# A change to a kernel

A Trainium2 kernel in raw Bass. Each change is traced through the code before it is run; then its result is given, and at the end why.

## The inputs

From the reference program:

~~~python
D_MODEL = 1024
BATCH = 1
SEQ = 512
DEPTH = 2
DEC_BATCH = 8
DEC_SEQ = 8
PAST_LEN = 1024
PAGE_SIZE = 128
N_A = DEPTH // 2
N_B = DEPTH - N_A
D_RNN = D_MODEL
LRU_BW = 256
LRU_BLOCKS = D_RNN // LRU_BW
CONV_W = 4
LRU_C = 8.0
HEAD_DIM = 64
N_HEADS = D_MODEL // HEAD_DIM
N_KV = max(1, N_HEADS // 8)
GROUP = N_HEADS // N_KV
WINDOW = 128
D_FF = ((8 * D_MODEL // 3 + 127) // 128) * 128
EPS = 1e-6
NEG = -1e30
kernel_name = 'yoco_hawk_swa_sink_alibi_decoder'
_drawn_inputs = setup_inputs
def setup_inputs(seed: int = 0) -> dict:
    key = jax.random.key(seed)
    ks = iter(jax.random.split(key, 40))
    f32 = jnp.float32
    def nrm(shape, scale):
        return jax.random.normal(next(ks), shape, f32) * scale
    win_buf = min(WINDOW, PAST_LEN)
    a0 = jax.random.uniform(next(ks), (N_A, D_RNN), f32, 0.9, 0.999)
    s0 = a0 ** (1.0 / LRU_C)
    lam = jnp.log(s0) - jnp.log1p(-s0)
    return {
        'x_prompt': nrm((BATCH, SEQ, D_MODEL), 1.0),
        'x_sample': nrm((DEC_BATCH, DEC_SEQ, D_MODEL), 1.0),
        'state_rg_h': nrm((N_A, DEC_BATCH, D_RNN), 0.5),
        'state_rg_conv': nrm((N_A, DEC_BATCH, CONV_W - 1, D_RNN), 1.0),
        'cache_k': nrm((DEC_BATCH, win_buf, N_KV, HEAD_DIM), 1.0),
        'cache_v': nrm((DEC_BATCH, win_buf, N_KV, HEAD_DIM), 1.0),
        'ffn1_norm': 1.0 + nrm((DEPTH, D_MODEL), 0.01),
        'ffn1_w_gu': nrm((DEPTH, D_MODEL, 2 * D_FF), D_MODEL ** -0.5),
        'ffn1_w_down': nrm((DEPTH, D_FF, D_MODEL), D_FF ** -0.5),
        'mix_norm': 1.0 + nrm((DEPTH, D_MODEL), 0.01),
        'ffn2_norm': 1.0 + nrm((DEPTH, D_MODEL), 0.01),
        'ffn2_w_gu': nrm((DEPTH, D_MODEL, 2 * D_FF), D_MODEL ** -0.5),
        'ffn2_w_down': nrm((DEPTH, D_FF, D_MODEL), D_FF ** -0.5),
        'rg_w_in': nrm((N_A, D_MODEL, 2 * D_RNN), D_MODEL ** -0.5),
        'rg_conv_w': nrm((N_A, CONV_W, D_RNN), CONV_W ** -0.5),
        'rg_conv_b': nrm((N_A, D_RNN), 0.01),
        'rg_w_a': nrm((N_A, LRU_BLOCKS, LRU_BW, LRU_BW), LRU_BW ** -0.5),
        'rg_b_a': nrm((N_A, D_RNN), 0.01),
        'rg_w_x': nrm((N_A, LRU_BLOCKS, LRU_BW, LRU_BW), LRU_BW ** -0.5),
        'rg_b_x': nrm((N_A, D_RNN), 0.01),
        'rg_lambda': lam,
        'rg_w_out': nrm((N_A, D_RNN, D_MODEL), D_RNN ** -0.5),
        'kv_norm': 1.0 + nrm((D_MODEL,), 0.01),
        'w_kv': nrm((D_MODEL, 2 * N_KV * HEAD_DIM), D_MODEL ** -0.5),
        'attn_w_q': nrm((N_B, D_MODEL, N_HEADS * HEAD_DIM), D_MODEL ** -0.5),
        'attn_sinks': nrm((N_B, N_HEADS), 1.0),
        'attn_w_o': nrm((N_B, N_HEADS * HEAD_DIM, D_MODEL), (N_HEADS * HEAD_DIM) ** -0.5),
        'final_norm': 1.0 + nrm((D_MODEL,), 0.01),
    }
def setup_inputs(seed=0):
    import zlib
    import numpy as np
    out = dict(_drawn_inputs(seed))
    spreads = {}
    factors = {'ffn1_norm': 8.0,
     'mix_norm': 16.37,
     'ffn2_norm': 27.992,
     'rg_b_a': 40.622,
     'rg_b_x': 35.471,
     'kv_norm': 127.086,
     'final_norm': 200.0,
     'rg_conv_b': 4.651,
     'attn_sinks': 64.0}
    for name, (base, spread) in spreads.items():
        noise = np.random.default_rng([zlib.crc32(name.encode()), seed]).standard_normal(out[name].shape)
        drawn = base * np.exp(spread * noise) if base else spread * noise
        out[name] = __import__('jax').numpy.asarray(drawn.astype(out[name].dtype))
    for name, factor in factors.items():
        out[name] = (out[name] * factor).astype(out[name].dtype)
    return out
~~~

## The kernel

This version passes the check below. Parts that the changes do not touch are left out, as marked.

~~~python
from contextlib import ExitStack
import concourse.bass as bass
from concourse import mybir
F32 = mybir.dt.float32
F32R = mybir.dt.float32r
ALU = mybir.AluOpType
ACT = mybir.ActivationFunctionType
AX_X = mybir.AxisListType.X
P = 128
D_MODEL, SEQ, DEC_BATCH, DEC_SEQ = 1024, 512, 8, 8
NS = DEC_BATCH * DEC_SEQ
NT = SEQ + NS
HT = NT // 2
KD = D_MODEL // P
FT = 22
HF = FT // 2
CONV_W = 4
HEAD_DIM, N_HEADS, N_KV = 64, 16, 2
WINDOW = 128
NBLK = SEQ // WINDOW
NKEY = WINDOW + NS
EPS = 1e-6
PRE = CONV_W - 1
# ... lines 24 to 36 left out
CHUNKS = ((0, 8), (8, 16), (16, 22))
# ... lines 38 to 76 left out
def build(nc, A):
# ... lines 78 to 90 left out
    with ExitStack() as ctx:
        def sb(name, shape, dt=F32):
            return ctx.enter_context(nc.sbuf_tensor(name, shape, dt))
        def sem(name):
            return ctx.enter_context(nc.semaphore(name))
# ... lines 96 to 98 left out
        with ExitStack() as plain:
            xs_hi_f, xs_lo_f, act_hi_f, act_lo_f, gw_f = (
                plain.enter_context(nc.sbuf_tensor(name + "_f", [P, n], F32)) for name, n in SHARED)
# ... lines 102 to 107 left out
        rstd = sb("rstd", [P, NT])
        ssum = sb("ssum", [P, NT])
        sq = sb("sq", [P, 2, NT])
        std = sq[:, 0, :]
        params = sb("params_sb", [P, N_VEC, KD])
        ones = sb("ones_sb", [P, P])
        ident = sb("ident_sb", [P, P])
        eps = sb("eps_sb", [P, 1])
        sinks = sb("sinks_sb", [P, N_HEADS + 1])
        TW = 8 * HT
        temp = sb("temp", [P, TW])
        KW = 1792
        keep = sb("keep", [P, KW])
        ps = ctx.enter_context(nc.psum_tensor("ps", [P, 8, 512], F32))
# ... lines 122 to 198 left out
        dve_evac = sem("dve_evac")
# ... lines 200 to 205 left out
        stat_sum = sem("stat_sum")
        std_made = sem("std_made")
        rstd_made = sem("rstd_made")
# ... lines 209 to 277 left out
        exp_made = sem("exp_made")
        prob_ready = sem("prob_ready")
        prob_turned = sem("prob_turned")
        pt_ready = sem("pt_ready")
        pv_done = sem("pv_done")
        o_hi_made = sem("o_hi_made")
        att_ready = sem("att_ready")
# ... lines 285 to 296 stand in the diff
        def evac(j):
            return dve_done[j + 1]
        def slot_free(pe, j):
            if j < 2:
                return
            if j - 2 in act_jobs:
                pe.wait_ge(act_evac, 4 * (j - 1 - dve_done[j - 1]))
            else:
                pe.wait_ge(dve_evac, dve_done[j - 1])
# ... lines 306 to 313 left out
        def std_raw(j):
            if j in kv_jobs:
                return (act_hi_f, act_lo_f)[j - base["kv"]][:, 6 * NT:6 * NT + D_MODEL]
            at = BW * STD_BLOCK[slot_of[j]]
            return raw[:, at:at + KT[j] * P]
        def xb(s, p, first, n=1):
            at = p * X_BLOCKS + first
            return s[:, at * HT:(at + n) * HT].rearrange("p (b n) -> p b n", b=n)
        def xs_at(s, k):
            return s[:, k * NT:(k + 1) * NT]
        def act_tile(a, k):
            return a[:, k * NT:(k + 1) * NT]
# ... lines 326 to 329 left out
        EVEN = ((0, HT), (HT, HT))
# ... lines 331 to 334 left out
        def ps2(slot, n=HT):
            return ps[:, 2 * slot:2 * slot + 2, 0:n]
        def two(ap, n=2):
            return ap.rearrange("p (a n) -> p a n", a=n)
# ... lines 339 to 341 left out
        def sample_cols(a):
            return a[:, 0:KD * NT].rearrange("p (m n) -> p m n", m=KD)[:, :, SEQ:NT].rearrange(
                "p m (b t) -> p m b t", b=DEC_BATCH)
        sample_o = ps[:, 4:6, :].rearrange("p a n -> p (a n)").rearrange("p (b n) -> p b n", b=DEC_BATCH)
# ... lines 346 to 350 left out
        def pairs_of(f, c):
            u0, u1 = CHUNKS[c]
            return FT * f + u0, FT * f + u1, base["dn", f, c]
        block = ctx.enter_context(nc.Block())
        @block.sync
        def _(sp):
            def load_pair(g):
                f, u = divmod(g, FT)
                gate_row, up_row = (A["w_gu"][2 * FT * f + 2 * u + i] for i in range(2))
# ... lines 360 to 362 left out
            def pair(g, g0, c0):
# ... lines 364 to 366 left out
                elif c0 > 0:
                    a, b = run_of[c0 - 1]
                    last = max(j for j in range(a, b) if slot_of[j] // 2 == g % 2 and j not in kv_jobs)
                    sp.wait_ge(lo_made, last + 1)
# ... lines 371 to 384 left out
            def ffn(f):
                for c in range(len(CHUNKS)):
# ... lines 387 to 414 left out
            for half in range(2):
                t = slice(HT * half, HT * (half + 1))
                for first, last in (Y_STORES, [(m, m + 1) for m in Y_ORDER])[half]:
                    if first < Y_DVE:
                        sp.wait_ge(y_out, Y_DVE * half + last)
                    else:
                        sp.wait_ge(y_out_pool, (KD - Y_DVE) * half + last - Y_DVE)
                    sp.dma_start(A["yT"][first:last, :, t].rearrange("m p n -> p m n"),
                                 x[:, first:last, t]).then_inc(stored, 16)
# ... lines 424 to 426 left out
        def _(pe):
# ... lines 428 to 475 left out
            def first_pair(f, g, c0, stat):
# ... lines 477 to 480 left out
                if c0 > 0:
                    pe.wait_ge(dve_evac, evac(c0 - 2))
# ... lines 483 to 488 left out
                def p5(i, p):
                    if i == 0:
                        if c0 > 0:
                            pe.wait_ge(dve_evac, evac(c0 - 1))
# ... lines 493 to 516 left out
            def pair(g, g0, c0, middle=None):
                a = bank_a(g)
                pe.wait_ge(a_lo_made, g + 1)
                if g == 2 * FT + 1:
                    pe.wait_ge(dve_evac, evac(base["kv"]))
                if g - g0 >= 2:
                    pe.wait_ge(hid_made, g - 1)
                elif g == g0:
                    pe.wait_ge(dve_evac, evac(c0 - 2))
# ... lines 526 to 531 left out
                if g == g0:
                    pe.wait_ge(dve_evac, evac(c0 - 1))
# ... lines 534 to 536 left out
            def first_stats(i):
# ... lines 538 to 543 left out
                if i == 3:
                    ins.then_inc(stat_sum, 1)
            def stats(s):
# ... lines 547 to 550 left out
                ins.then_inc(stat_sum, 1)
            def turn_values():
                pe.wait_ge(dve_evac, evac(base["kv"] + 1))
# ... lines 554 to 556 left out
                nc.tensor.transpose(ps[0:NS, 7, 0:P], v_t[:, SEQ:NT], ident[:, :]).then_inc(v_turned, 1)
# ... lines 558 to 576 left out
            def recurrent():
# ... lines 578 to 588 left out
                for n in range(KD // 2):
# ... lines 590 to 596 left out
                    if n == 0:
                        pe.wait_ge(std_made, 2)
# ... lines 599 to 632 left out
            def key_value():
                j = base["kv"]
                job(j, 2, KD, hid_tile, w=0, ready=lambda k: (xs_ready, KD + k + 1))
                pe.wait_ge(std_made, 4)
                job(j + 1, 3, KD, hid_tile, w=1)
            def attention():
                def scores(h):
# ... lines 640 to 643 left out
                    elif h == 0:
                        pe.wait_ge(std_made, 5)
                        pe.wait_ge(k_dup_made, 1)
                    pe.wait_ge(dve_evac, evac(base["q"] + (m if h != 1 else KD - 2)))
# ... lines 648 to 664 left out
                def values(h):
                    m, p, g = h // 2, 64 * (h % 2), h // 8
                    pe.wait_ge(pt_ready, h + 1)
                    if h == 0:
                        pe.wait_ge(dve_evac, evac(base["q"] + KD - 1))
                    if h % 2 == 0 and m >= 2:
                        pe.wait_ge(att_ready, m - 1)
                    for b in range(NBLK):
                        for t in ([0] if b == 0 else [2 * b - 1, 2 * b]):
                            kb = b if t == 2 * b else b - 1
                            ins = nc.tensor.matmul(ps[p:p + 64, 2 + m % 2, b * P:(b + 1) * P],
# ... lines 676 to 717 left out
            def sample_scores(s):
                for g in range(N_KV):
# ... lines 720 to 728 left out
                    for b in range(4 * s, 4 * s + 4):
                        bank, c = (4, 0)[g] + b // 2, (b % 2) * NKEY
                        q = q_s[r, b, :]
                        nc.tensor.matmul(ps[r, bank, c:c + WINDOW], q, kc[r, b, :], start=True, stop=True)
                        ins = nc.tensor.matmul(ps[r, bank, c + WINDOW:c + NKEY], q, kdup[r, g, SEQ:NT],
                                               start=True, stop=True)
                    ins.then_inc(sample_scored, 1)
            def turn_sample(s):
                pe.wait_ge(sample_prob, s + 1)
                for b in range(4 * s, 4 * s + 4):
                    c = (b % 4) * P
                    nc.tensor.transpose(ps[:, 4 + 2 * s, c:c + P], s_s[:, b, 0:WINDOW], ident[:, :])
                    ins = nc.tensor.transpose(ps[0:NS, 5 + 2 * s, c:c + P], s_s[:, b, WINDOW:NKEY], ident[:, :])
                ins.then_inc(sample_turned, 1)
            def half_job(j, c, tiles=range(KD)):
                for k in tiles:
                    hi, lo = hid_tile(k)
                    for n, (a, b) in enumerate(((w_hi, hi), (w_hi, lo), (w_lo, hi))):
                        ins = nc.tensor.matmul(ps[:, 2 * (j % 2) + c, 0:HT], wv(a, j % 2, k), halves(b, HT * c, HT),
# ... lines 748 to 755 left out
                ins.then_inc(sample_pv, 1)
            ffn(0, 0)
            recurrent()
            recurrent_out()
            ffn(1, 2)
            ffn(2, 3)
# ... lines 762 to 775 stand in the diff
                if c in kv_jobs:
                    act.wait_ge(kv_landed, 32)
                else:
                    act.wait_ge(raw_landed[slot_of[c]], landed_at[c])
                if c >= 2:
                    act.wait_ge(job_done, c - 1)
                nc.scalar.activation(w_hi[:, c % 2, 0:KT[c] * P], std_raw(c), ACT.Copy).then_inc(hi_made, 1)
# ... lines 783 to 785 left out
            def hi_a(g):
# ... lines 787 to 789 left out
                nc.scalar.activation(gv(g_hi, A11, 2), pair_raw(g, R_A11, 2), ACT.Copy).then_inc(a_hi_made, 1)
            def hi_a22(g):
                if g:
                    act.wait_ge(p4_done, g)
                nc.scalar.activation(gv(g_hi, A22), pair_raw(g, R_A22), ACT.Copy).then_inc(a22_hi_made, 1)
            def hi_x12(g):
# ... lines 796 to 798 left out
                nc.scalar.activation(gv(g_hi, X1, 2), pair_raw(g, R_X1, 2, 3), ACT.Copy).then_inc(x12_hi_made, 1)
            def hi_x43(g):
# ... lines 801 to 803 left out
                nc.scalar.activation(gv(g_hi, X4, 2), pair_raw(g, R_A21, 2, 3), ACT.Copy).then_inc(x43_hi_made, 1)
            def snap_v2(g):
# ... lines 806 to 808 left out
                nc.scalar.activation(s7, ps[:, bank_a(g), 0:HT], ACT.Copy).then_inc(snapv2_made, 1)
# ... lines 810 to 812 left out
            def hid_hi(g, tile, c0):
# ... lines 814 to 816 left out
                nc.scalar.activation(act_tile(act_hi, tile), y, ACT.Copy).then_inc(hid_hi_made, 1)
            def snap_1(g):
# ... lines 819 to 821 left out
                nc.scalar.activation(s1, ps[:, bank_a(g), 0:HT], ACT.Copy).then_inc(snap1_made, 1)
            def snap_5(g):
# ... lines 824 to 826 left out
                nc.scalar.activation(s5, ps[:, bank_a(g) + 2, 0:HT], ACT.Copy).then_inc(snap5_made, 1)
            def snap_v1(g):
                act.wait_ge(p6_done, g + 1)
                nc.scalar.activation(s2, ps[:, bank_a(g), 0:HT], ACT.Copy).then_inc(snapv1_made, 1)
# ... lines 831 to 850 left out
            def kv_hi(n):
# ... lines 852 to 855 left out
                nc.scalar.activation(act_tile(act_hi, n), x[:, n, :], ACT.Copy,
                                     scale=params[:, MIX_GAIN[1], n:n + 1]).then_inc(xs_hi_made, 1)
            def first_windows(g, stat, c0):
# ... lines 859 to 863 left out
                act.wait_ge(cmb_ready, 12 * (g // FT) + 12)
                snap_5(g)
                snap_v1(g)
                if g == 2 * FT:
# ... lines 868 to 885 left out
            def ffn(f, s, stat_in, stat_out):
                for c in range(len(CHUNKS)):
# ... lines 888 to 895 left out
                    last = c == len(CHUNKS) - 1
# ... lines 897 to 909 left out
            def x_scaled_to(f, p, t, blocks):
                tile = p if blocks == 0 else p + N_PAIR
                dst = t[:, B11:B12 + 1:B12 - B11, :] if blocks == 0 else t[:, B21:B22 + 1, :]
                nc.scalar.activation(dst, two(x[:, tile, :]), ACT.Copy,
                                     scale=params[:, FFN_GAIN[f], tile:tile + 1]).then_inc(xg_made, 1)
            def x_hi(f, i, first, n):
                p, t = i, X_TEMPS[f][i]
                nc.scalar.activation(xb(xs_hi, p, first, n), t[:, first:first + n, :], ACT.Copy).then_inc(cmb_hi, 1)
# ... lines 918 to 927 left out
            def split_x(s, m, stat, x_job):
                n = NORD[m]
                act.wait_ge(dve_evac, evac(x_job))
                if s is not None:
                    nc.scalar.activation(xs_at(xs_hi, n), x[:, n, :], ACT.Copy,
                                         scale=params[:, MIX_GAIN[s], n:n + 1]).then_inc(xs_hi_made, 1)
# ... lines 934 to 943 left out
            def root(stat):
                act.wait_ge(stat_sum, stat + 1)
                nc.scalar.activation(two(std), ps[:, 6:8, 0:HT], ACT.Sqrt, bias=eps[:, 0:1],
                                     scale=1.0 / D_MODEL).then_inc(std_made, 1)
            def mixer_out(j0, f, stat):
                for m in range(KD):
# ... lines 950 to 952 left out
                    act.wait_ge(dve_evac, evac(j0 + m))
# ... lines 954 to 973 left out
            def lru_constants():
                act.wait_ge(lam_abs, 1)
                nc.scalar.activation(lam[:, 1, :], lam[:, 0, :], ACT.Exp, scale=-1.0).then_inc(lam_exp, 1)
            def recurrent():
                def round_conv(m):
                    act.wait_ge(xc_made, m + 1)
                    nc.scalar.activation(conv_hi[:, conv_at(m):conv_at(m) + NP], xc[:, m % 4, :],
                                         ACT.Copy).then_inc(xc_hi_made, 1)
                def round_y(m):
                    act.wait_ge(y_made, m + 1)
                    nc.scalar.activation(act_tile(act_hi, m), tmp[m % 2][:, 0:NT], ACT.Copy).then_inc(y_hi_made, 1)
# ... lines 985 to 989 left out
                for n in range(KD // 2):
# ... lines 991 to 998 left out
                    for q in range(4):
# ... lines 1000 to 1004 left out
                        nc.scalar.activation(two(dst[:, m % 2, :]), ps2((j % 2, 2, 3, j % 2)[q], NP // 2), ACT.Sigmoid,
                                             bias=params[:, vec, m:m + 1]).then_inc(act_evac, 1)
# ... lines 1007 to 1014 left out
                    for m in pair:
                        nc.scalar.activation(tt[:, m % 2, :], rr[:, m % 2, :], ACT.Tanh,
                                             scale=ndecay[:, m:m + 1]).then_inc(tanh_made, 1)
                    act.wait_ge(tanh_made, 2 * n + 2)
                    for m in pair:
                        nc.scalar.activation(rr[:, m % 2, :], rr[:, m % 2, :], ACT.Exp,
                                             scale=decay[:, m:m + 1]).then_inc(a_made, 1)
# ... lines 1022 to 1027 left out
                    for m in pair:
                        act.wait_ge(m2_made, m + 1)
                        nc.scalar.activation(tt[:, m % 2, :], tt[:, m % 2, :], ACT.Sqrt).then_inc(mult_made, 1)
                    for m in pair:
                        act.wait_ge(dve_evac, evac(base["gate", m]))
# ... lines 1033 to 1038 left out
            def attention():
# ... lines 1040 to 1044 left out
                for h in range(1, N_HEADS + 1):
# ... lines 1046 to 1051 left out
                    nc.scalar.activation(pt[q % 2][:, 0:512], ps[:, 6, :], ACT.Copy)
                    nc.scalar.activation(pt[q % 2][:, 512:7 * P], ps[:, 7, 0:3 * P], ACT.Copy).then_inc(pt_ready, 1)
# ... lines 1054 to 1063 left out
                for g in range(N_KV):
                    for h2 in range(2):
                        nc.scalar.activation(sample_place(act_hi, g, h2), sample_part(g, h2),
                                             ACT.Copy).then_inc(o_hi_made, 1)
            def exponentials(h):
                b0 = 4 if h % 2 == 0 else 0
                o = 4 * (h % 2)
                two_banks = ps[:, b0:b0 + 2, :].rearrange("p a n -> p (a n)")
                act.wait_ge(max_made, h + 1)
                nc.scalar.activation(sink_exp[:, o:o + 4], neg_max[:, o:o + 4], ACT.Exp, bias=sinks[:, h:h + 1])
                if h >= 2:
                    act.wait_ge(prob_turned, h - 1)
                for b in range(NBLK):
                    t = slice(256 * b + (0 if b else P), 256 * (b + 1))
                    ins = nc.scalar.activation(prob[h % 2][:, t], two_banks[:, t], ACT.Exp,
                                               bias=neg_max[:, o + b:o + b + 1],
                                               accum_out=row_sum[:, o + b:o + b + 1])
                ins.then_inc(exp_made, 1)
            def sample_exponentials(s):
                o = slice(4 * s, 4 * s + 4)
                act.wait_ge(sample_max, s + 1)
                nc.scalar.activation(sink_exp[:, o], neg_max[:, o], ACT.Exp, bias=sinks[:, N_HEADS:N_HEADS + 1])
                for b in range(4 * s, 4 * s + 4):
                    ins = nc.scalar.activation(s_s[:, b, :], s_s[:, b, :], ACT.Exp, bias=neg_max[:, b:b + 1],
                                               accum_out=row_sum[:, b:b + 1])
                ins.then_inc(sample_exp, 1)
            def copy_turned(s):
                act.wait_ge(sample_turned, s + 1)
                b = slice(4 * s, 4 * s + 4)
                nc.scalar.activation(ptc[:, b, :].rearrange("p b n -> p (b n)"), ps[:, 4 + 2 * s, :], ACT.Copy)
                nc.scalar.activation(ptn[0:NS, b, :].rearrange("p b n -> p (b n)"), ps[0:NS, 5 + 2 * s, :],
                                     ACT.Copy).then_inc(sample_pt, 1)
            def round_o(m):
                act.wait_ge(pv_done, 2 * m + 2)
                nc.scalar.activation(act_hi[:, m * NT:m * NT + SEQ], ps[:, 2 + m % 2, :], ACT.Copy).then_inc(o_hi_made, 1)
            act.dma_start(params[:, :, :], A["params"]).then_inc(params_loaded, 16)
            for m in range(N_PAIR, KD):
                act.dma_start(x[:, m, :], A["xT"][m]).then_inc(x_loaded[m], 16)
            act.dma_start(ones[:, :], A["ones"]).then_inc(consts_loaded, 16)
            act.dma_start(eps[:, :], A["eps"]).then_inc(consts_loaded, 16)
            act.wait_ge(params_loaded, 16)
            for i, p in enumerate(range(N_PAIR)):
# ... lines 1106 to 1121 left out
            ffn(0, 0, 0, 1)
            root(1)
            recurrent()
            mixer_out(base["wout"], 1, 2)
            ffn(1, None, 2, 3)
            ffn(2, 2, 3, 4)
            root(4)
# ... lines 1129 to 1138 stand in the diff
            def mark(ins):
                chain[0] += 1
                ins.then_inc(dve_chain, 1)
                return chain[0]
            def own(ins):
                dve.wait_ge(dve_chain, mark(ins))
            def sub(out, a, b, made):
# ... lines 1146 to 1164 left out
            def sum_x14(g):
                dve.wait_ge(pair_landed[g % 2], 32 * (g // 2 + 1))
                nc.vector.tensor_tensor(pair_raw(g, R_X1, 2), pair_raw(g, R_A21).broadcast_to([P, 2, BW]),
                                        pair_raw(g, R_A22, 2), ALU.add).then_inc(x14_made, 1)
            def sum_x23(g):
                dve.wait_ge(x14_made, g + 1)
                dve.wait_ge(a_lo_made, g + 1)
                nc.vector.tensor_tensor(pair_raw(g, R_A11), pair_raw(g, R_X1), pair_raw(g, R_A11),
                                        ALU.add).then_inc(x2_made, 1)
                dve.wait_ge(x2_made, g + 1)
                nc.vector.tensor_tensor(pair_raw(g, R_A12), pair_raw(g, R_A11), pair_raw(g, R_A12),
                                        ALU.add).then_inc(x3_made, 1)
            def gate_sum(g):
# ... lines 1178 to 1184 left out
                nc.vector.tensor_tensor(two(y), ps[:, b:b + 2, 0:HT], two(s12), ALU.add).then_inc(y_sum_made, 1)
            def gate_scaled(g):
                dve.wait_ge(y_sum_made, g + 1)
                nc.vector.tensor_tensor(y, y, rstd[:, :], ALU.mult).then_inc(y_scaled, 1)
            def up_second(g):
                dve.wait_ge(snapv2_made, g + 1)
                dve.wait_ge(snap5_made, g + 1)
                nc.vector.tensor_tensor(c22, s7, s5, ALU.add).then_inc(c22_made, 1)
# ... lines 1193 to 1199 stand in the diff
                nc.vector.tensor_tensor(y[:, 0:HT], ps[:, bank_a(g), 0:HT], y[:, 0:HT], ALU.mult).then_inc(hid_made, 1)
            def hid_lo(g, tile):
                dve.wait_ge(hid_hi_made, g + 1)
                sub(act_tile(act_lo, tile), y, act_tile(act_hi, tile).bitcast(F32), hid_ready)
            def window(g, g0, g1, c0):
                if g > g0:
# ... lines 1206 to 1224 left out
            def first_windows(g, stat):
# ... lines 1226 to 1229 left out
                if g == 2 * FT:
# ... lines 1231 to 1236 left out
                if g == 2 * FT:
# ... lines 1238 to 1248 left out
            def ffn(f, s, stat_in, stat_out):
                for c in range(len(CHUNKS)):
# ... lines 1251 to 1253 left out
                    for g in range(g0 + 2 * (c == 0), g1):
                        window(g, g0, g1, c0)
                        if g == 2 * FT + 2:
# ... lines 1257 to 1261 left out
                    hid_lo(g1 - 1, g1 - 1 - g0)
                    last = c == len(CHUNKS) - 1
                    if f == 1 and last:
                        mixer_out(c0, 2, stat_out, -0.5)
                        continue
                    for m in range(KD):
# ... lines 1268 to 1277 stand in the diff
                        elif m == 5:
                            sum_x14(g1)
                            lo_a(g1)
                            sum_x23(g1)
                        elif m == 6:
                            lo_x12(g1)
# ... lines 1284 to 1307 left out
            def split_x(s, m, stat):
                n = NORD[m]
                if s is not None:
                    dve.wait_ge(xs_hi_made, KD * s + m + 1)
                    nc.vector.scalar_tensor_tensor(xs_at(xs_lo, n), x[:, n, :], params[:, MIX_GAIN[s], n:n + 1],
# ... lines 1313 to 1316 left out
            def add_square(m, stat):
# ... lines 1318 to 1320 left out
                if m >= 1 and (stat, m) != (6, KD - 1):
                    nc.vector.tensor_tensor(ssum[:, :], ssum[:, :], sq[:, m % 2, :], ALU.add).then_inc(ss_added, 1)
            def invert(stat):
                dve.wait_ge(std_made, stat + 1)
                nc.vector.reciprocal(rstd[:, :], std).then_inc(rstd_made, 1)
                dve.wait_ge(rstd_made, stat + 1)
            def mixer_out(j0, f, stat, scale=1.0):
                g = FT * f
                for m in range(KD):
                    j, n = j0 + m, NORD[m]
                    dve.wait_ge(job_done, j + 1)
                    dve.wait_ge(dve_evac, evac(j - 1))
                    nc.vector.scalar_tensor_tensor(two(x[:, n, :]), ps2(j % 2), scale, two(x[:, n, :]), ALU.mult,
                                                   ALU.add).then_inc(dve_evac, 1)
# ... lines 1335 to 1358 left out
            def lru_constants():
                v = params[:, V_LAM, :]
                nc.vector.scalar_tensor_tensor(lam[:, 0, :], v, -1.0, v, ALU.mult, ALU.max).then_inc(lam_abs, 1)
                dve.wait_ge(lam_exp, 1)
                own(nc.vector.tensor_scalar(lam[:, 2, :], lam[:, 1, :], 2.0, None, ALU.add))
                own(nc.vector.reciprocal(lam[:, 3, :], lam[:, 2, :]))
                own(nc.vector.tensor_tensor(lam[:, 2, :], lam[:, 1, :], lam[:, 3, :], ALU.mult))
                own(nc.vector.tensor_tensor(lam[:, 3, :], lam[:, 2, :], lam[:, 2, :], ALU.mult))
                own(nc.vector.tensor_scalar(lam[:, 4, :], lam[:, 3, :], 1.0 / 17, None, ALU.mult))
                for k in range(7, 0, -1):
                    own(nc.vector.scalar_tensor_tensor(lam[:, 4, :], lam[:, 4, :], 1.0 / (2 * k + 1), lam[:, 3, :],
                                                       ALU.add, ALU.mult))
                own(nc.vector.scalar_tensor_tensor(lam[:, 5, :], lam[:, 4, :], 1.0, lam[:, 2, :], ALU.add, ALU.mult))
# ... lines 1372 to 1375 left out
            def recurrent():
                nc.vector.memset(xe[:, :, 0:PRE], 0.0)
                dve.wait_ge(state_loaded, 16)
                def evacuate_x(m, j):
# ... lines 1380 to 1388 left out
                    nc.vector.tensor_tensor(seg(xe[:, r, :], PRE, DEC_SEQ),
                                            ps[:, 2 * (j % 2) + 1, 256:256 + NS].rearrange("p (b t) -> p b t", b=DEC_BATCH),
                                            rstd[:, SEQ:NT].rearrange("p (b t) -> p b t", b=DEC_BATCH),
                                            ALU.mult).then_inc(dve_evac, 1)
                def conv(m):
                    r = m % 2
                    dve.wait_ge(dve_evac, evac(base["xr", m]))
# ... lines 1396 to 1399 left out
                    for k in range(1, CONV_W):
                        ins = nc.vector.scalar_tensor_tensor(xc[:, m % 4, :], xe[:, r, k:k + NP],
# ... lines 1402 to 1411 left out
                def evacuate_gate(m, j):
                    dve.wait_ge(job_done, j + 1)
                    nc.vector.tensor_tensor(two(gate[:, m % 2, :]), ps2(j % 2), two(rstd[:, :]),
                                            ALU.mult).then_inc(dve_evac, 1)
# ... lines 1416 to 1421 left out
                def scan(m):
# ... lines 1423 to 1432 left out
                    nc.vector.tensor_tensor_scan(hh[r], rr[:, r, :], ii[:, r, :], 0.0, ALU.mult,
                                                 ALU.add).then_inc(h_made, 1)
# ... lines 1435 to 1481 left out
            def keys():
# ... lines 1483 to 1492 left out
                for h in range(N_KV):
                    r = slice(64 * h, 64 * h + 64)
                    ins = nc.vector.tensor_tensor(two(kdup[r, h, :]), k_acc[r], two(rstd[r, :]), ALU.mult)
                ins.then_inc(dve_evac, 1)
            def values():
                j = base["kv"]
                dve.wait_ge(job_done, j + 2)
                nc.vector.tensor_tensor(two(v_t), ps2(3), two(rstd[:, :]), ALU.mult).then_inc(dve_evac, 1)
            def keep_values():
                dve.wait_ge(v_turned, 1)
                nc.vector.tensor_copy(v_tok[:, 0:NBLK, :].rearrange("p b n -> p (b n)"), ps[:, 6, :])
                nc.vector.tensor_copy(v_tok[0:NS, NBLK, :], ps[0:NS, 7, 0:P]).then_inc(v_tok_made, 1)
            def attention():
                j0 = base["q"]
                scale = HEAD_DIM ** -0.5
# ... lines 1508 to 1510 left out
                for m in range(KD):
# ... lines 1512 to 1517 left out
                    for p in range(2):
                        t = (2 * (m % 4) + p) * DEC_SEQ
                        ins = nc.vector.scalar_tensor_tensor(
# ... lines 1521 to 1523 left out
                    ins.then_inc(dve_evac, 1)
# ... lines 1525 to 1547 left out
                for g in range(N_KV):
                    dve.wait_ge(o_hi_made, KD + 2 * g + 2)
                    for h2 in range(2):
                        ins = nc.vector.tensor_tensor(sample_place(act_lo, g, h2), sample_part(g, h2),
                                                      sample_place(act_hi, g, h2).bitcast(F32), ALU.subtract)
                ins.then_inc(att_ready, 1)
            def maximum(h):
                o = 4 * (h % 2)
                two_banks = ps[:, 4 - 4 * (h % 2):6 - 4 * (h % 2), :].rearrange("p a n -> p (a n)")
                dve.wait_ge(scores_done, h + 1)
                dve.wait_ge(alibi_made, h + 1)
                for b in range(NBLK):
                    c = 0 if b else P
                    v = two_banks[:, 256 * b + c:256 * (b + 1)]
                    ins = nc.vector.tensor_tensor_reduce(v, v, alibi[:, h % 2, c:], 1.0, sinks[:, h:h + 1], ALU.add,
                                                         ALU.max, neg_max[:, o + b:o + b + 1])
                own(ins)
                nc.vector.tensor_scalar(neg_max[:, o:o + 4], neg_max[:, o:o + 4], -1.0, None,
                                        ALU.mult).then_inc(max_made, 1)
            def normalise(h):
                o = 4 * (h % 2)
                dve.wait_ge(exp_made, h + 1)
                own(nc.vector.tensor_tensor(inv_den[:, o:o + 4], row_sum[:, o:o + 4], sink_exp[:, o:o + 4], ALU.add))
                own(nc.vector.reciprocal(inv_den[:, o:o + 4], inv_den[:, o:o + 4]))
# ... lines 1572 to 1576 left out
            def sample_maximum(s):
                seqs = slice(4 * s, 4 * s + 4)
                pairs = lambda v: v.rearrange("p (c a) n -> p c a n", a=2)
                for g in range(N_KV):
# ... lines 1581 to 1583 left out
                    src = ps[r, b0:b0 + 2, 0:2 * NKEY].rearrange("p c (a n) -> p c a n", a=2)
                    dst = pairs(s_s[r, seqs, :])
                    nc.vector.tensor_tensor(dst[:, :, :, 0:WINDOW], src[:, :, :, 0:WINDOW],
                                            bias_c[r, :].unsqueeze(1).unsqueeze(1).broadcast_to([64, 2, 2, WINDOW]), ALU.add)
                    ins = nc.vector.tensor_tensor(dst[:, :, :, WINDOW:NKEY], src[:, :, :, WINDOW:NKEY],
                                                  pairs(bias_n[r, seqs, :]), ALU.add)
                ins.then_inc(bias_added, 1)
                dve.wait_ge(bias_added, s + 1)
                own(nc.vector.tensor_reduce(neg_max[:, seqs], s_s[:, seqs, :], AX_X, ALU.max))
                nc.vector.tensor_scalar(neg_max[:, seqs], neg_max[:, seqs], sinks[:, N_HEADS:N_HEADS + 1], -1.0,
                                        ALU.max, ALU.mult).then_inc(sample_max, 1)
            def sample_normalise(s):
                seqs = slice(4 * s, 4 * s + 4)
                dve.wait_ge(sample_exp, s + 1)
                own(nc.vector.tensor_tensor(inv_den[:, seqs], row_sum[:, seqs], sink_exp[:, seqs], ALU.add))
                own(nc.vector.reciprocal(inv_den[:, seqs], inv_den[:, seqs]))
                nc.vector.tensor_tensor(s_s[:, seqs, :], s_s[:, seqs, :],
                                        inv_den[:, seqs].unsqueeze(2).broadcast_to([P, 4, NKEY]),
                                        ALU.mult).then_inc(sample_prob, 1)
            def rest_o(m):
                dve.wait_ge(o_hi_made, m + 1)
                t = slice(m * NT, m * NT + SEQ)
                nc.vector.tensor_tensor(act_lo[:, t], ps[:, 2 + m % 2, :], act_hi[:, t].bitcast(F32),
# ... lines 1607 to 1617 left out
            ffn(0, 0, 0, 1)
            invert(1)
            recurrent()
            mixer_out(base["wout"], 1, 2)
            ffn(1, None, 2, 3)
            ffn(2, 2, 3, 4)
            invert(4)
# ... lines 1625 to 1638 stand in the diff
            pool.dma_start(ident[:, :], A["ident"]).then_inc(misc_loaded, 16)
            pool.dma_start(sinks[:, :], A["sinks"]).then_inc(misc_loaded, 16)
            pool.dma_start(A["ck_out"], A["cache_k"][:, DEC_SEQ:, :]).then_inc(side_stored, 16)
            pool.dma_start(A["cv_out"], A["cache_v"][:, DEC_SEQ:, :]).then_inc(side_stored, 16)
            pool.dma_start(st_in, A["st_in"]).then_inc(state_loaded, 16)
            def save_conv(m):
                r = m % 2
                pool.wait_ge(dve_evac, evac(base["xr", m]))
# ... lines 1647 to 1650 left out
            def save_h(m):
                pool.wait_ge(h_made, m + 1)
                last = SEQ + PRE + DEC_SEQ - 1
                nc.gpsimd.tensor_copy(st_out[:, m, 0:1], hh[m % 2][:, SEQ - 1:SEQ])
                nc.gpsimd.tensor_copy(
                    st_out[:, m, 1 + PRE:1 + PRE + DEC_BATCH],
                    hh[m % 2][:, last:last + SEG * (DEC_BATCH - 1) + 1:SEG]).then_inc(h_saved, 1)
# ... lines 1658 to 1673 left out
            pool.wait_ge(dve_evac, evac(base["kv"]))
# ... lines 1675 to 1677 left out
            pool.wait_ge(dve_evac, evac(base["kv"] + 1))
            keep = slice(SEQ - WINDOW, NT)
# ... lines 1680 to 1683 left out
            pool.wait_ge(p4_done, FT * 3)
# ... lines 1685 to 1690 left out
            pool.wait_ge(stat_sum, 5)
            pool.wait_ge(k_dup_made, 1)
            for h in range(N_HEADS):
                if h >= 2:
                    pool.wait_ge(max_made, h - 1)
                nc.gpsimd.tensor_scalar(alibi[:, h % 2, :], dist, 2.0 ** (-8.0 * (h + 1) / N_HEADS), None,
# ... lines 1697 to 1703 stand in the diff
def kernel(**inputs):
    import numpy as np
    import concourse.bacc as bacc
    from concourse.bass_utils import run_bass_kernel_spmd
    a = {k: np.asarray(v) for k, v in inputs.items()}
    f32 = np.float32
# ... lines 1710 to 1713 left out
    for l in range(2):
        for which in ("ffn1", "ffn2"):
            g = chunks(a[f"{which}_w_gu"][l]).reshape(2, FT, P, D_MODEL)
            gu.append(g.transpose(1, 0, 2, 3).reshape(2 * FT, P, D_MODEL))
            w = a[f"{which}_w_down"][l]
            for half in range(2):
                dn.append(chunks(w[half * HF * P:(half + 1) * HF * P]))
    w_in = chunks(a["rg_w_in"][0])
    ax = np.stack([a["rg_w_a"][0], a["rg_w_x"][0]])
    ax = ax.reshape(2, 4, 2, P, 2, P).transpose(1, 3, 4, 0, 2, 5).reshape(4, P, D_MODEL)
# ... lines 1724 to 1740 left out
    states = np.concatenate([a["state_rg_h"][0].T, a["state_rg_conv"][0].reshape(-1, D_MODEL).T], axis=1)
    arrays = {
        "xT": np.concatenate([a["x_prompt"][0], a["x_sample"].reshape(NS, D_MODEL)]).T.reshape(KD, P, NT),
        "params": np.stack(vecs).reshape(N_VEC, KD, P).transpose(2, 0, 1),
        "ones": np.ones((P, P), f32),
        "ident": np.eye(P, dtype=f32),
        "eps": np.full((P, 1), EPS, f32),
        "sinks": np.concatenate([np.broadcast_to(sinks, (P, N_HEADS)), np.repeat(sinks, DEC_SEQ)[:, None]], axis=1),
# ... lines 1749 to 1761 left out
    outs = {"yT": (KD, P, NT), "st_out": (P, KD, NSTATE), "k_new": (P, WINDOW + NS), "v_new": (P, WINDOW + NS),
# ... lines 1763 to 1772 left out
    y = r["yT"].reshape(D_MODEL, NT).T
    st = r["st_out"].transpose(1, 0, 2).reshape(D_MODEL, NSTATE).T
# ... lines 1775 to 1779 left out
    out = (y[None, :SEQ], y[SEQ:].reshape(DEC_BATCH, DEC_SEQ, D_MODEL),
           st[None, 0:c0], st[None, None, c0:c1], new["k"][None, :WINDOW], new["v"][None, :WINDOW],
           st[None, c1:c2], st[c2:].reshape(1, DEC_BATCH, PRE, D_MODEL), rolled["k"], rolled["v"])
    return tuple(np.ascontiguousarray(o) for o in out)
~~~

## The check

Each version is built for the chip and then run in the instruction-level simulator with its race detector on. The run must end, and the outputs must be finite and agree with the reference within bounds. A version can fail by a data race, a semaphore race, a deadlock, NaN or inf, wrong values, a read of memory that it has not written, or a refusal by the build. The simulator fills memory that was never written with NaN and refuses most reads of bytes that still belong to an earlier tile.

## Change 1, to the kernel above

~~~diff
--- before.py
+++ after.py
@@ -285,12 +285,24 @@
         y_out = sem("y_out")
         y_out_pool = sem("y_out_pool")
         x_scaled = sem("x_scaled")
+        tok_summed = sem("tok_summed")
+        tok_kept = sem("tok_kept")
+        tok_added = sem("tok_added")
+        tok_rooted = sem("tok_rooted")
+        tok_inverted = sem("tok_inverted")
+        diag_made = sem("diag_made")
+        inv_spread = sem("inv_spread")
+        inv_kept = sem("inv_kept")
         FFN_GAIN = [V_F1A, V_F2A, V_F1B, V_F2B]
         MIX_GAIN = [V_MA, V_KV, V_MB]
         FFN_STAT = [0, 2, None, 5]
-        Y_DVE = 5
+        Y_DVE = 6
         Y_STORES = ((0, 2), (2, Y_DVE), (Y_DVE, KD))
-        Y_ORDER = (0, 5, 1, 2, 6, 3, 4, 7)
+        Y_ORDER = (0, 1, 6, 2, 3, 4, 7, 5)
+        TB = 96
+        tok_sum, tok_all, tok_std, tok_inv = (temp[0:TB, 8 * i:8 * i + 6] for i in range(4))
+        tok_diag = temp[0:TB, HT:HT + NT].rearrange("p (h n) -> p h n", h=2)
+        tok_ps = [ps[0:TB, 4 + i, 0:12].rearrange("p (b e) -> p b e", b=6)[:, :, 0] for i in range(2)]
         dve_done = [0]
         for j in range(NJ):
             dve_done.append(dve_done[-1] + (j not in act_jobs))
@@ -762,14 +774,20 @@
             attention()
             out_product(base["wo"], 2)
             ffn(3, 5)
+            def token_sums(i, squares):
+                for b in range(6):
+                    ins = nc.tensor.matmul(ps[0:TB, 4 + i, 2 * b:2 * b + 2], squares[:, TB * b:TB * (b + 1)],
+                                           ones[:, 0:2], start=True, stop=True)
+                ins.then_inc(tok_summed, 1)
             pe.wait_ge(ss_added, (KD - 1) * 6 - 1)
-            for c, (o, width) in enumerate(EVEN):
-                nc.tensor.matmul(ps[:, 6 + c, 0:width], ones[:, :], ssum[:, o:o + width], start=True, stop=False)
+            token_sums(0, ssum)
             pe.wait_ge(sq_made, KD * 6)
-            for c, (o, width) in enumerate(EVEN):
-                ins = nc.tensor.matmul(ps[:, 6 + c, 0:width], ones[:, :], sq[:, (KD - 1) % 2, o:o + width],
-                                       start=False, stop=True)
-            ins.then_inc(stat_sum, 1)
+            token_sums(1, sq[:, (KD - 1) % 2, :])
+            for h in range(2):
+                pe.wait_ge(diag_made, h + 1)
+                for bank in (6 + h, h):
+                    nc.tensor.matmul(ps[:, bank, 0:HT], ones[0:TB, :], tok_diag[:, h, :], start=True,
+                                     stop=True).then_inc(inv_spread, 1)
         @block.scalar
         def _(act):
             def prep(c):
@@ -1129,10 +1147,17 @@
             attention()
             mixer_out(base["wo"], 3, 5)
             ffn(3, None, 5, 6)
-            root(6)
+            act.wait_ge(tok_summed, 1)
+            nc.scalar.activation(tok_sum, tok_ps[0], ACT.Copy).then_inc(tok_kept, 1)
+            act.wait_ge(tok_added, 1)
+            nc.scalar.activation(tok_std, tok_all, ACT.Sqrt, bias=eps[0:TB, 0:1],
+                                 scale=1.0 / D_MODEL).then_inc(tok_rooted, 1)
             for m in range(Y_DVE, KD):
                 nc.scalar.activation(x[:, m, :], x[:, m, :], ACT.Copy,
                                      scale=params[:, V_FIN, m:m + 1]).then_inc(x_scaled, 1)
+            for h in range(2):
+                act.wait_ge(inv_spread, 2 * h + 2)
+                nc.scalar.activation(rstd[:, HT * h:HT * (h + 1)], ps[:, h, 0:HT], ACT.Copy).then_inc(inv_kept, 1)
         @block.vector
         def _(dve):
             chain = [0]
@@ -1193,7 +1218,7 @@
             def hidden(g):
                 dve.wait_ge(silu_made, g + 1)
                 dve.wait_ge(c22_made, g + 1)
-                if FT + CHUNKS[2][0] <= g < 2 * FT:
+                if g % FT >= CHUNKS[2][0]:
                     own(nc.vector.tensor_tensor(y, y, rstd[:, :], ALU.mult))
                 nc.vector.tensor_tensor(y[:, HT:NT], y[:, HT:NT], c22, ALU.mult)
                 dve.wait_ge(p4_done, g + 1)
@@ -1268,10 +1293,12 @@
                         j, n = c0 + m, NORD[m]
                         acc = ps2(j % 2)
                         dve.wait_ge(job_done, j + 1)
-                        own(nc.vector.scalar_tensor_tensor(acc, acc, -0.5, two(rstd[:, :]), ALU.mult, ALU.mult))
+                        if not last:
+                            own(nc.vector.scalar_tensor_tensor(acc, acc, -0.5, two(rstd[:, :]), ALU.mult, ALU.mult))
                         if j:
                             dve.wait_ge(dve_evac, evac(j - 1))
-                        nc.vector.tensor_tensor(two(x[:, n, :]), acc, two(x[:, n, :]), ALU.add).then_inc(dve_evac, 1)
+                        nc.vector.scalar_tensor_tensor(two(x[:, n, :]), acc, -0.5 if last else 1.0, two(x[:, n, :]),
+                                                       ALU.mult, ALU.add).then_inc(dve_evac, 1)
                         prep_next(j)
                         if last:
                             split_x(s, m, stat_out)
@@ -1625,14 +1652,23 @@
             attention()
             mixer_out(base["wo"], 3, 5)
             ffn(3, None, 5, 6)
-            dve.wait_ge(std_made, 7)
+            dve.wait_ge(tok_kept, 1)
+            dve.wait_ge(tok_summed, 2)
+            nc.vector.tensor_tensor(tok_all, tok_ps[1], tok_sum, ALU.add).then_inc(tok_added, 1)
+            dve.wait_ge(tok_rooted, 1)
+            nc.vector.reciprocal(tok_inv, tok_std).then_inc(tok_inverted, 1)
+            dve.wait_ge(tok_inverted, 1)
+            for h in range(2):
+                nc.vector.tensor_tensor(tok_diag[:, h, :].rearrange("p (b n) -> p b n", b=3),
+                                        ident[0:TB, 0:TB].unsqueeze(1).broadcast_to([TB, 3, TB]),
+                                        tok_inv[:, 3 * h:3 * h + 3].unsqueeze(2).broadcast_to([TB, 3, TB]),
+                                        ALU.mult).then_inc(diag_made, 1)
             for half in range(2):
                 t = slice(HT * half, HT * (half + 1))
-                nc.vector.reciprocal(rstd[:, t], std[:, t]).then_inc(rstd_made, 1)
-                dve.wait_ge(rstd_made, 7 + half)
+                dve.wait_ge(inv_spread, 2 * half + 1)
                 for m in range(Y_DVE):
-                    nc.vector.scalar_tensor_tensor(x[:, m, t], x[:, m, t], params[:, V_FIN, m:m + 1], rstd[:, t],
-                                                   ALU.mult, ALU.mult).then_inc(y_out, 1)
+                    nc.vector.scalar_tensor_tensor(x[:, m, t], x[:, m, t], params[:, V_FIN, m:m + 1],
+                                                   ps[:, 6 + half, 0:HT], ALU.mult, ALU.mult).then_inc(y_out, 1)
         @block.gpsimd
         def _(pool):
             pool.wait_ge(x12_lo_made, 1)
@@ -1697,7 +1733,7 @@
                                         ALU.mult).then_inc(alibi_made, 1)
             pool.wait_ge(x_scaled, KD - Y_DVE)
             for half in range(2):
-                pool.wait_ge(rstd_made, 7 + half)
+                pool.wait_ge(inv_kept, half + 1)
                 t = slice(HT * half, HT * (half + 1))
                 for m in range(Y_DVE, KD):
                     nc.gpsimd.tensor_tensor(x[:, m, t], x[:, m, t], rstd[:, t], ALU.mult).then_inc(y_out_pool, 1)
~~~

### Trace

1. The diff, hunk by hunk.
 - Setup: eight semaphores; `Y_DVE` 5→6; new `Y_ORDER`; `TB = 96`; `tok_sum/tok_all/tok_std/tok_inv` in `temp[0:96]` columns 0–29; `tok_diag` in columns 288–863; `tok_ps` views of banks 4 and 5.
 - PE tail: column sums into banks 6/7 replaced by `token_sums` into banks 4/5, then spreads into banks 6, 0, 7, 1.
 - ACT tail: `root(6)` removed; copy, Sqrt, scaling of x tiles 6–7, then two copies into `rstd`.
 - DVE `hidden`: the `rstd` multiply now applies for every `g % 22 >= 16`.
 - DVE down evacuation: the last chunk drops the `rstd` product; the add becomes `scalar_tensor_tensor`.
 - DVE tail: add, reciprocal, diagonal, then y read from PSUM.
 - Pool tail waits on `inv_kept`.

2. Shapes. NT = 576 = 6·96 and HT = 288 = 3·96. `temp` has 8·288 = 2304 columns, so column 863 fits. The four small views occupy 0–5, 8–13, 16–21 and 24–29, disjoint from each other and from 288. `tok_ps` takes columns 0, 2, …, 10 of 12, giving [96, 6].

3. Is the FFN algebra kept? For c = 0, 1 the evacuation still computes acc·(-0.5)·rstd, then acc·1.0 + x. For c = 2, pairs 16–21 multiply y by `rstd` in `hidden`, and x gets acc·(-0.5) + x. The down product contracts over hidden rows while `rstd` varies by token column, so both placements are equal. For f = 1 the last chunk goes to `mixer_out(c0, 2, stat_out, -0.5)` and `continue`s; its pairs 38–43 were scaled before and still are. Pairs 16–21, 60–65 and 82–87 are newly scaled, matching f = 0, 2, 3. No pair is scaled twice or missed.

4. Is the new y multiply ordered? It follows `silu_made >= g+1`, and `own` waits for its completion before the products with `c22` and the PSUM bank. `hid_hi` reads y only after the later products. Could `rstd` already belong to the next statistic? The last chunk's `hidden` precedes its down evacuations on DVE, and `invert(1)` and `invert(4)` stand after the `ffn` call. For f = 3 the new `rstd` writer is the ACT tail. The exact place of the f = 2 inversion at its first windows is left out, but it precedes pair 60.

5. Does removing `own(acc…)` lose an order? The single instruction reads acc after `job_done >= j+1` and x after `evac(j-1)`, whose count covers the earlier chunk's write of the same x tile. It has one PSUM tensor and one SBUF tensor. `dve_evac` still goes up once per job, so the PE slot waits keep their meaning.

6. PE sums. `ss_added >= 41`: stats 1–5 give 7 each and stat 6 gives 6, because (6, 7) is excluded; that totals 41. First trip b = 0: stationary `ssum[:, 0:96]` (K 128, M 96), moving `ones[:, 0:2]`, output `ps[0:96, 4, 0:2]`. Middle b = 3: columns 288:384 to 6:8. Last b = 5: columns 480:576 to 10:12. Each start clears bits in the bank and quadrants, yet the Trainium skill's PSUM page says only bits, not data, are cleared. No later matmul accumulates onto these, so the earlier columns survive. `sq_made >= 48` guards the `sq[:, 1]` read.

7. Are banks 4 and 5 still read by someone? Down jobs use `ps2(j % 2)`, banks 0–3. The pair windows' snapshots precede `hid_made` and the hidden split that the down jobs need, and `ss_added` 41 follows evacuation of down jobs. ACT's read of bank 4 begins at `tok_summed` 1 while PE may write bank 5: different banks. DVE reads bank 5 only after `tok_summed >= 2`. Each increment is on the sixth matmul, and matmuls complete in program order.

8. Is `temp` free? ACT writes `tok_sum` after `tok_summed` 1, which follows DVE's `ss_added`, which follows down jobs, which follow every hidden tile. Window temporaries are therefore dead on both engines. Some aliases of `temp` are left out of the printout; earlier mixers' uses all lie before ffn(3).

9. The statistic chain. ACT copy → `tok_kept`; DVE adds `tok_ps[1]` to `tok_sum` → `tok_added`; ACT takes Sqrt with scale 1/1024 and `eps[0:96]` → `tok_rooted`; DVE reciprocal → `tok_inverted`, waited on before use. Every read has its wait, including the same-engine one. Only one input of the add is PSUM. No cycle: PE needs neither ACT nor DVE tail work until `diag_made`.

10. Diagonal and spread. For h, `ident[0:96, 0:96]` broadcast to [96, 3, 96] times `tok_inv[:, 3h:3h+3]` broadcast gives column 96b+n nonzero only at row n. `ones[0:96, :]` transposed sums K = 96 rows, so all 128 partitions get inv of token 288h+96b+n. `ident` was loaded and used by PE in `turn_values`, whose results DVE waited for through `v_turned`, so this first printed DVE read is ordered after the load.

11. Spread counts: bank 6→1, bank 0→2, bank 7→3, bank 1→4. DVE waits 1 for bank 6 and 3 for bank 7; ACT waits 2 for bank 0 and 4 for bank 1. Could banks 0/1 still be under evacuation? `diag_made` is incremented by DVE after all its evacuations, and `sq_made` 48 stands before too. At every moment PE, DVE and ACT hold different banks.

12. `rstd` rewrite. ACT writes after `inv_spread` 2, hence after `diag_made` 1 and after DVE's last `rstd` reads, which were closed by `own` or `y_scaled` waits. Pool reads half 0 after `inv_kept` 1 while ACT writes the disjoint second half.

13. x scaling on ACT, m = 6, 7: it follows `tok_added`, hence all squares and the last evacuation. Pool waits `x_scaled >= 2` = 8 − 6. DVE touches m 0–5 only, and its `scalar_tensor_tensor` has one PSUM input.

14. Stores. Half 0: `y_out` 2, 6; pool 2. Half 1: `y_out` 7, 8, 9, 10, 11, 12 for m 0–5; pool 3, 4 for m 6, 7. DVE makes 12, Pool 4. `Y_ORDER` holds each tile once, and the stores number 3 + 8 = 11 as before.

15. Removed signals: `stat_sum` 7, `std_made` 7, `rstd_made` 7 and 8. The printed waits on them (`std_made` 7, `rstd_made` 7+half, `root(6)`) go as well. Eight more semaphores against the 256 on the core, of which some are reserved, cannot be totalled from the print.

16. Weighing. No fault was found. The riskiest access is the PE write of banks 0 and 1 in the spread, closed by `pe.wait_ge(diag_made, h + 1)`; next is the reuse of `temp`, closed through `ss_added`. What remains is residual risk in unseen aliases and builder rules. The forecast is a pass.

Verdict before the run: it passes the check (chance of passing: 88 in 100).

### Result

The version passed the check. It also gave the right result on a Trainium2 chip.

## Why change 1 passed

A near version failed with a data race:

~~~text
PsumBankConflict: PSUM bank conflict (core 0): Activation READ(ps) and the earlier DVE READ(ps) both use PSUM bank 6, partitions 0-31, and nothing orders them: the earlier instruction is DVE instruction #2133 and engine Activation is only synchronized with DVE instructions through #2126.
[cut]
~~~

From that version to this one:

~~~diff
--- before.py
+++ after.py
@@ -786,6 +786,7 @@
             for h in range(2):
                 pe.wait_ge(diag_made, h + 1)
-                nc.tensor.matmul(ps[:, 6 + h, 0:HT], ones[0:TB, :], tok_diag[:, h, :], start=True,
-                                 stop=True).then_inc(inv_spread, 1)
+                for bank in (6 + h, h):
+                    nc.tensor.matmul(ps[:, bank, 0:HT], ones[0:TB, :], tok_diag[:, h, :], start=True,
+                                     stop=True).then_inc(inv_spread, 1)
         @block.scalar
         def _(act):
@@ -1156,6 +1157,6 @@
                                      scale=params[:, V_FIN, m:m + 1]).then_inc(x_scaled, 1)
             for h in range(2):
-                act.wait_ge(inv_spread, h + 1)
-                nc.scalar.activation(rstd[:, HT * h:HT * (h + 1)], ps[:, 6 + h, 0:HT], ACT.Copy).then_inc(inv_kept, 1)
+                act.wait_ge(inv_spread, 2 * h + 2)
+                nc.scalar.activation(rstd[:, HT * h:HT * (h + 1)], ps[:, h, 0:HT], ACT.Copy).then_inc(inv_kept, 1)
         @block.vector
         def _(dve):
@@ -1665,5 +1666,5 @@
             for half in range(2):
                 t = slice(HT * half, HT * (half + 1))
-                dve.wait_ge(inv_spread, half + 1)
+                dve.wait_ge(inv_spread, 2 * half + 1)
                 for m in range(Y_DVE):
                     nc.vector.scalar_tensor_tensor(x[:, m, t], x[:, m, t], params[:, V_FIN, m:m + 1],
~~~

The weakest place is the tail, where DVE and Activation both consume the spread inverse. DVE multiplies x by `ps[:, 6 + half, 0:HT]`, while Activation copies the same values into `rstd` for Pool. PE now writes each half twice, `for bank in (6 + h, h)`, so `inv_spread` reaches 1, 2, 3, 4 for banks 6, 0, 7, 1. DVE waits `2 * half + 1` and reads bank 6, then 7. Activation waits `2 * h + 2` and reads bank 0, then 1. The two readers never share a bank, so their missing mutual order is harmless.

In the near version one product per half served both: Activation waited `h + 1` and DVE `half + 1`, and both read bank `6 + h`. The message names exactly that kind of pair, an Activation READ and DVE #2133 READ on bank 6, partitions 0-31, with Activation synchronized only through #2126. #2133 is likely one of DVE's half-0 y products. The bound likely comes from `diag_made` through PE.

The deciding rule is in the message and the PSUM skill page: two engines may not use one bank and quadrant together unordered, read against read included. The skill page reports measured errors and wrong data for that case. The near version on a chip: not run.

The trace in hindsight. The forecast was right. Step 11 decided it: it recounted bank 6→1, bank 0→2, bank 7→3, bank 1→4 and noted that PE, DVE and ACT hold different banks. Step 16 ranked the PE write of banks 0 and 1 first; the near run points instead to the two readers, which step 11 had already separated. Step 8 rested on left-out aliases of `temp`, step 4 on the unseen place of the f = 2 inversion, step 12 partly on `y_scaled` waits whose printed use is incomplete, and step 15 on an unformed semaphore total. The pass settles these doubts for the simulator and the build, and the reported chip run gave the right result.

To carry over. When a change lets a second engine read a PSUM result, check that it is ordered against the first reader or reads another bank, since two reads of one bank and quadrant also conflict; then recount the shared semaphore for each consumer.
